# A change to a kernel

A Trainium2 kernel in Tile for eight cores. Each change is traced through the code before it is run; then its result is given, and at the end why.

## The inputs

From the reference program:

~~~python
D_MODEL = 1024
BATCH = 1
SEQ = 512
DEPTH = 1
ATT_HEADS = 8
ATT_HEAD_DIM = 64
ATT_WIDTH = ATT_HEADS * ATT_HEAD_DIM
ROPE_FRACTION_DIV = 4
ATT_ROPE_DIM = ATT_HEAD_DIM // ROPE_FRACTION_DIV
ROPE_THETA = 500000.0
IDX_HEADS = 4
IDX_DIM = 64
IDX_ROPE_DIM = IDX_DIM // ROPE_FRACTION_DIV
TOPK_MAX = 256
Q_BLOCK = 128
RET_HEADS = 4
RET_QK_DIM = 64
RET_V_DIM = 128
RET_QK_WIDTH = RET_HEADS * RET_QK_DIM
RET_V_WIDTH = RET_HEADS * RET_V_DIM
RET_CHUNK = 128
RET_THETA = 10000.0
MIX_WIDTH = ATT_WIDTH + RET_V_WIDTH
SPLITS = (ATT_WIDTH, ATT_WIDTH, ATT_WIDTH, ATT_WIDTH,
          IDX_HEADS * IDX_DIM, IDX_DIM, IDX_HEADS,
          RET_QK_WIDTH, RET_QK_WIDTH, RET_V_WIDTH, RET_V_WIDTH)
IN_WIDTH = 4 * ATT_WIDTH + IDX_HEADS * IDX_DIM + IDX_DIM + IDX_HEADS + 2 * RET_QK_WIDTH + 2 * RET_V_WIDTH
EPS = 1e-6
kernel_name = "hymba_dsa_retention_gated_layer"
_drawn_inputs = setup_float32
def setup_float32(seed: int = 0) -> dict:
    key = jax.random.key(0)
    kx, kg, kin, kout, kf = jax.random.split(key, 5)
    x = jax.random.normal(kx, (BATCH, SEQ, D_MODEL), jnp.float32)
    norm_gain = 1.0 + 0.02 * jax.random.normal(kg, (DEPTH, D_MODEL), jnp.float32)
    w_in = jax.random.normal(kin, (DEPTH, D_MODEL, IN_WIDTH), jnp.float32) * (D_MODEL ** -0.5)
    w_out = jax.random.normal(kout, (DEPTH, MIX_WIDTH, D_MODEL), jnp.float32) * (MIX_WIDTH ** -0.5)
    final_gain = 1.0 + 0.02 * jax.random.normal(kf, (D_MODEL,), jnp.float32)
    return {"x": x, "norm_gain": norm_gain, "w_in": w_in, "w_out": w_out, "final_gain": final_gain}
def setup_float32(seed=0):
    import zlib
    import numpy as np
    out = dict(_drawn_inputs(seed))
    spreads = {}
    factors = {'norm_gain': 2.987, 'final_gain': 2.874}
    for name, (base, spread) in spreads.items():
        noise = np.random.default_rng([zlib.crc32(name.encode()), seed]).standard_normal(out[name].shape)
        drawn = base * np.exp(spread * noise) if base else spread * noise
        out[name] = __import__('jax').numpy.asarray(drawn.astype(out[name].dtype))
    for name, factor in factors.items():
        out[name] = (out[name] * factor).astype(out[name].dtype)
    return out
def setup_inputs():
    return {k: jnp.asarray(v).astype(jnp.bfloat16) for k, v in setup_float32(0).items()}
~~~

## The kernel

This version passes the check below.

~~~python
import numpy as np
import ml_dtypes
import concourse.bass as bass
import concourse.tile as tile
from concourse import mybir
from concourse.libnrt import PhysicalAddress, get_dma_mask_from_physical, logical_to_physical_core_id
BF = mybir.dt.bfloat16
F32 = mybir.dt.float32
ALU = mybir.AluOpType
ACTF = mybir.ActivationFunctionType
AX = mybir.AxisListType
GROUPS = [list(range(8))]
PE, DVE, ACT = mybir.EngineType.PE, mybir.EngineType.DVE, mybir.EngineType.Activation
EPS = 1e-6
NEG = -1.0e36
def input_shard_spec():
    return {"x": (None, ("core_a", "core_b"), None)}
def _route(arm, rank):
    me = arm.logical % 8
    phys = logical_to_physical_core_id(arm.logical - me + rank, arm.node_id_4)
    pa = PhysicalAddress.from_phys(phys, node_id=arm.node_id_4)
    return me, pa, get_dma_mask_from_physical(arm.pa.phys, phys)
def _engines_from(arm, rank):
    phys = logical_to_physical_core_id(arm.logical - arm.logical % 8 + rank, arm.node_id_4)
    return bin(get_dma_mask_from_physical(phys, arm.pa.phys)).count("1")
def _tables():
    def ang(pos, half, theta):
        inv = 1.0 / (theta ** (np.arange(half, dtype=np.float64) / half))
        return pos[None, :].astype(np.float64) * inv[:, None]
    gam = 1.0 - 2.0 ** (-5.0 - np.arange(4, dtype=np.float64))
    per = np.zeros((8, 128, 1536), np.float32)
    pf = np.zeros((8, 128, 34), np.float32)
    for c in range(8):
        s = c % 2
        own = np.arange(64 * c, 64 * c + 64)
        sib = np.arange(64 * (c ^ 1), 64 * (c ^ 1) + 64)
        tok = np.concatenate([own, sib])
        a = ang(tok, 8, 500000.0)
        cosA = np.ones((128, 128)); sinA = np.zeros((128, 128))
        for h in range(2):
            cosA[h * 64:h * 64 + 8] = np.cos(a); cosA[h * 64 + 8:h * 64 + 16] = np.cos(a)
            sinA[h * 64:h * 64 + 8] = -np.sin(a); sinA[h * 64 + 8:h * 64 + 16] = np.sin(a)
        b = ang(tok, 32, 10000.0)
        c64 = np.concatenate([np.cos(b), np.cos(b)], 0)
        s64 = np.concatenate([-np.sin(b), np.sin(b)], 0)
        per[c, :, 0:128] = cosA
        ao = a[:, :64].T
        for hl in range(2):
            q = slice(hl * 64, hl * 64 + 64)
            pf[c, q, 0:8] = np.cos(ao); pf[c, q, 8:16] = np.cos(ao)
            pf[c, q, 16:24] = -np.sin(ao); pf[c, q, 24:32] = np.sin(ao)
        pf[c, :, 32] = np.tile(np.where(own + 1 < 128, 2.0 * (own + 1) - 512, -257.0), 2)
        per[c, :, 128:256] = sinA
        for hh in range(2):
            dec = (gam[2 * s + hh] ** (256.0 - tok)) * 0.125
            per[c, hh * 64:hh * 64 + 64, 256:384] = c64 * dec
            per[c, hh * 64:hh * 64 + 64, 384:512] = s64 * dec
            for blk in range(2):
                dq = gam[2 * blk + hh] ** (own - 256.0)
                per[c, hh * 64:hh * 64 + 64, 512 + blk * 64:576 + blk * 64] = c64[:, :64] * dq
                per[c, hh * 64:hh * 64 + 64, 640 + blk * 64:704 + blk * 64] = s64[:, :64] * dq
        for u in range(2):
            key = (16 * np.arange(2)[:, None, None] + 64 * np.arange(8)[None, :, None] + 32 * u
                   + np.arange(16)[None, None, :]).reshape(-1)
            tiny = ((0x0D80 - key).astype(np.uint16)).view(ml_dtypes.bfloat16).astype(np.float32)
            per[c, u * 64:u * 64 + 64, 768:1024] = np.where(key[None, :] <= own[:, None], tiny[None, :], NEG)
        for ss in range(2):
            for p in range(4):
                R = 2 * p + ss
                key = np.concatenate([64 * R + np.arange(64), 64 * (R ^ 1) + np.arange(64)])
                per[c, :, 1024 + ss * 256 + p * 64:1024 + ss * 256 + p * 64 + 64] = key[:, None] <= own[None, :]
    st = np.zeros((128, 512), np.float32)
    for h in range(2):
        for d in range(16):
            st[h * 64 + (d + 8) % 16, h * 64 + d] = 1.0
        for d in range(64):
            st[h * 64 + (d + 32) % 64, 128 + h * 64 + d] = 1.0
    st[:, 256:384] = np.eye(128)
    for r in range(128):
        st[r, 384 + r % 64] = 1.0
        st[r, 448 + r % 64] = 1.0
    return per.astype(ml_dtypes.bfloat16), st.astype(ml_dtypes.bfloat16), pf
def kernel(tc, ins, outs):
    nc = tc.nc
    x = ins["x"][0]
    w_in = ins["w_in"][0]
    w_out = ins["w_out"][0]
    gain = ins["norm_gain"]
    fgain = ins["final_gain"]
    out = outs[0][0]
    per_np, st_np, pf_np = _tables()
    per_d = nc.inline_tensor(per_np, name="per_core")
    st_d = nc.inline_tensor(st_np, name="stat_bf")
    pf_d = nc.inline_tensor(pf_np, name="per_core_f")
    pid = nc.sync.partition_id()
    s = pid % 2
    with tc.sbuf_pool(name="sb", bufs=1) as sb, tc.psum_pool(name="ps", bufs=1) as pp, \
            tc.sbuf_pool(name="wk", bufs=4) as wk, tc.manual_schedule():
        def T(shape, dt, name, pool=None, **kw):
            return (pool or sb).tile(shape, dt, name=name, **kw)
        def bank(name, tag, dt=F32, cols=512, parts=128):
            return pp.tile([parts, cols], dt, name=name, tag=tag, bufs=(3 if tag == "W" else 1))
        nc.scalar.preload_act_table(ACTF.Exp)
        x_sb = T([128, 1024], BF, "x_sb")
        nc.sync.dma_start(out=x_sb[0:64, :], in_=x[bass.ds(s * 64, 64), :])
        stat = T([128, 512], BF, "stat")
        nc.scalar.dma_start(out=stat[:], in_=st_d[:, :])
        g8 = T([8, 128], BF, "g8")
        nc.scalar.dma_start(out=g8[:], in_=gain.rearrange("o (a p) -> (o a) p", p=128))
        def wview(lo, n):
            return w_in[:, bass.ds(lo, n)].rearrange("(a p) c -> p a c", p=128)
        widx = T([128, 8, 324], BF, "widx")
        for g in range(2):
            nc.sync.dma_start(out=widx[:, g * 4:g * 4 + 4, :], in_=wview(2048, 324)[:, g * 4:g * 4 + 4, :])
        pf = T([128, 34], F32, "pf")
        nc.sync.dma_start(out=pf[:], in_=pf_d[bass.ds(pid, 1), :, :].rearrange("o p f -> (o p) f"))
        nc.sync.dma_start(out=x_sb[64:128, :], in_=x[bass.ds(64 - s * 64, 64), :])
        wk_a = T([128, 8, 256], BF, "wk_a")
        nc.sync.dma_start(out=wk_a[:], in_=wview(s * 256 + 512, 256))
        wv_a = T([128, 8, 256], BF, "wv_a")
        nc.sync.dma_start(out=wv_a[:], in_=wview(s * 256 + 1024, 256))
        per = T([128, 1536], BF, "per")
        nc.sync.dma_start(out=per[:], in_=per_d[bass.ds(pid, 1), :, :].rearrange("o p f -> (o p) f"))
        wk_r = T([128, 8, 128], BF, "wk_r")
        nc.sync.dma_start(out=wk_r[:], in_=wview(s * 128 + 2628, 128))
        wv_r = T([128, 8, 256], BF, "wv_r")
        wq_a = T([128, 8, 512], BF, "wq_a")
        wq_r = T([128, 8, 256], BF, "wq_r")
        wg = T([128, 2, 8, 256], BF, "wg")
        wo = T([128, 8, 1024], BF, "wo")
        fg = T([128, 512], BF, "fg")
        wov = w_out.rearrange("(a p) c -> p a c", p=128)
        def loads_after_ki(after):
            nc.gpsimd.tensor_copy(wv_r[0:1, 0, 0:1], after)
            nc.sync.dma_start(out=wv_r[:], in_=wview(s * 256 + 2884, 256))
            nc.sync.dma_start(out=wq_a[:], in_=wview(0, 512))
            nc.sync.dma_start(out=wq_r[:], in_=wview(2372, 256))
        def loads_after_kv(after):
            nc.gpsimd.tensor_copy(wg[0:1, 0, 0, 0:1], after)
            nc.sync.dma_start(out=wg[:, 0, :, :], in_=wview(s * 256 + 1536, 256))
            nc.sync.dma_start(out=wg[:, 1, :, :], in_=wview(s * 256 + 3396, 256))
            for hf in range(2):
                nc.sync.dma_start(out=fg[hf * 64:hf * 64 + 64, :],
                                  in_=fgain[hf * 512:hf * 512 + 512].unsqueeze(0).broadcast_to([64, 512]))
            nc.sync.dma_start(out=wo[:, 0:4, :], in_=wov[:, 0:4, :])
        def loads_after_gates(after):
            nc.gpsimd.tensor_copy(wo[0:1, 4, 0:1], after)
            nc.sync.dma_start(out=wo[:, 4:8, :], in_=wov[:, 4:8, :])
        pA, pR = stat[:, 0:128], stat[:, 128:256]
        ident = stat[:, 256:384]
        LL = stat[:, 384:512]
        IIb = stat[:, 384:448]
        cosA, sinA = per[:, 0:128], per[:, 128:256]
        cosKR, sinKR = per[:, 256:384], per[:, 384:512]
        cosQR, sinQR = per[:, 512:640], per[:, 640:768]
        ibias = per[:, 768:1024]
        maskT = per[:, 1024:1536].rearrange("q (s p r) -> q s p r", s=2, p=4)
        ki_all = T([128, 8, 2, 64], BF, "ki_all")
        kv_all = T([128, 8, 516], BF, "kv_all")
        kr_all = T([128, 8, 384], BF, "kr_all")
        fin_all = T([128, 8, 512], BF, "fin_all")
        sg = T([128, 8, 64], BF, "sg")
        warm = T([128, 512], BF, "warm")
        nc.vector.memset(warm[:], 0.0)
        nc.vector.memset(fin_all[:], 0.0)
        nc.vector.memset(sg[:], 0.0)
        mhalf = T([128, 4], F32, "mhalf")
        nc.gpsimd.memset(mhalf[:], -0.5)
        eps_c = T([128, 1], F32, "eps_c")
        nc.gpsimd.memset(eps_c[:], EPS)
        ones = T([128, 128], BF, "ones")
        nc.gpsimd.memset(ones[:], 1.0)
        qabd = T([128, 4, 128], BF, "qabd")
        nc.gpsimd.memset(qabd[:], 0.0)
        qrbd = T([128, 2, 128], BF, "qrbd")
        nc.gpsimd.memset(qrbd[:], 0.0)
        Bf = T([128, 8, 64], BF, "Bf")
        nc.gpsimd.memset(Bf[:], 0.0)
        top = T([128, 2, 64], F32, "top")
        nc.gpsimd.memset(top[:], -3.0e38)
        IIIIt = T([128, 128], F32, "IIII")
        nc.gpsimd.tensor_copy(IIIIt[:], LL)
        II, IIII = IIIIt[:, 0:64], IIIIt[:]
        swt = T([128, 128], F32, "swapf")
        for o in range(2):
            nc.gpsimd.tensor_copy(swt[:, o * 64:o * 64 + 64], ident[:, 64 - o * 64:128 - o * 64])
        swapf = swt[:]
        coll = tc.collective(replica_groups=GROUPS, shared_outs=[ki_all[:], kr_all[:], kv_all[:], sg[:], fin_all[:]], sems=6)
        cc = coll.__enter__()
        sem_ki, sem_kr, sem_kv, sem_g, *sem_f = cc.sems
        pwarm = bank("pwarm", "O")
        def keep_warm(n):
            for i in range(n):
                nc.tensor.matmul(pwarm[:], lhsT=warm[:, 0:128], rhs=warm[:], start=True, stop=True)
        keep_warm(8)
        pgt = bank("pgt", "S3", BF, 512)
        nc.tensor.transpose(pgt[:, 0:8], g8[:], ident[0:8, 0:8])
        gT = T([128, 8], F32, "gT")
        nc.vector.tensor_copy(gT[:], pgt[:, 0:8])
        xrt = [bank(f"xrt{g}", f"S{g}", BF, 512) for g in range(2)]
        for j in range(8):
            nc.tensor.transpose(xrt[j // 4][:, j % 4 * 64:j % 4 * 64 + 64], x_sb[0:64, j * 128:j * 128 + 128], ident[0:64, 0:64])
        keep_warm(3)
        junk = T([128, 1024], BF, "junk")
        ss = T([128, 1], F32, "ss")
        ms = T([128, 1], F32, "ms")
        rstd = T([128, 1], F32, "rstd")
        own, sib = slice(0, 64), slice(64, 128)
        nc.scalar.activation(junk[own, :], x_sb[own, :], ACTF.Square, accum_out=ss[own, :])
        xg = T([128, 8, 64], F32, "xg")
        uhl = T([128, 8, 2, 64], BF, "uhl")
        for g in range(2):
            q = slice(g * 4, g * 4 + 4)
            nc.vector.tensor_tensor(xg[:, q, :], xrt[g][:, 0:256].rearrange("p (a t) -> p a t", a=4),
                                    gT[:, q].unsqueeze(2).broadcast_to([128, 4, 64]), ALU.mult)
            nc.scalar.copy(uhl[:, q, 0, :], xg[:, q, :])
        nc.vector.tensor_scalar(ms[own, :], ss[own, :], 1.0 / 1024, EPS, ALU.mult, ALU.add)
        nc.gpsimd.tensor_tensor(rstd[own, :], ms[own, :], mhalf[own, 0:1], ALU.pow)
        for g in range(2):
            q = slice(g * 4, g * 4 + 4)
            nc.vector.tensor_tensor(uhl[:, q, 1, :], xg[:, q, :], uhl[:, q, 0, :], ALU.subtract)
        nc.scalar.activation(junk[sib, :], x_sb[sib, :], ACTF.Square, accum_out=ss[sib, :])
        pzk = bank("pzk", "S2")
        pzq = bank("pzq", "W")
        for a in range(8):
            w = uhl[:, a, :, :].rearrange("p h t -> p (h t)")
            nc.tensor.matmul(pzk[:, 0:68], lhsT=w, rhs=widx[:, a, 256:324], start=(a == 0), stop=(a == 7))
        for a in range(8):
            w = uhl[:, a, :, :].rearrange("p h t -> p (h t)")
            nc.tensor.matmul(pzq[:, 0:256], lhsT=w, rhs=widx[:, a, 0:256], start=(a == 0), stop=(a == 7))
        pdd = bank("pdd", "S3")
        nc.tensor.matmul(pdd[:, 0:1], lhsT=IIII[0:64, :], rhs=rstd[own, :], start=True, stop=True)
        rdd = T([128, 1], F32, "rdd")
        nc.vector.tensor_copy(rdd[:], pdd[:, 0:1])
        DII = T([128, 64], F32, "DII")
        nc.vector.tensor_scalar(DII[:], II, rdd[:], None, ALU.mult)
        def irope(z, n, nm):
            zr = T([128, n, 2, 64], F32, "zr" + nm)
            t1 = T([128, n, 16], F32, "t1" + nm)
            t2 = T([128, n, 16], F32, "t2" + nm)
            nc.vector.tensor_tensor(t1[:], z[:, :, 0:16], pf[:, 0:16].unsqueeze(1).broadcast_to([128, n, 16]), ALU.mult)
            for j in range(2):
                nc.vector.tensor_tensor(t2[:, :, j * 8:j * 8 + 8], z[:, :, 8 - j * 8:16 - j * 8],
                                        pf[:, 16 + j * 8:24 + j * 8].unsqueeze(1).broadcast_to([128, n, 8]), ALU.mult)
            for u in range(2):
                nc.scalar.copy(zr[:, :, u, 16:64], z[:, :, 16:64])
                nc.vector.tensor_tensor(zr[:, :, u, 0:16], t1[:], t2[:], ALU.add)
            return zr
        nc.vector.tensor_scalar(ms[sib, :], ss[sib, :], 1.0 / 1024, EPS, ALU.mult, ALU.add)
        nc.gpsimd.tensor_tensor(rstd[sib, :], ms[sib, :], mhalf[sib, 0:1], ALU.pow)
        keep_warm(3)
        zk_i = irope(pzk[:, 0:64].rearrange("p (h d) -> p h d", h=1), 1, "k")
        pki = bank("pki", "S0")
        nc.tensor.matmul(pki[:, 0:64], lhsT=zk_i[:, 0, :, :].rearrange("p u d -> p (u d)"), rhs=DII[:], start=True, stop=True)
        xs = T([128, 1024], BF, "xs")
        nc.vector.tensor_scalar(xs[:], x_sb[:], rstd[:], None, ALU.mult)
        zw = T([128, 4], F32, "zw")
        nc.scalar.copy(zw[:], pzk[:, 64:68])
        ki_s = T([128, 2, 64], BF, "ki_s")
        nc.scalar.copy(ki_s[:, 0, :], pki[:, 0:64])
        nc.vector.tensor_tensor(ki_s[:, 1, :], pki[:, 0:64], ki_s[:, 0, :], ALU.subtract)
        cc.remote_dma_broadcast_einops(ki_all[:], ki_s[:], remote_sem=sem_ki, repeat="R p h f -> S p R h f")
        loads_after_ki(ki_s[0:1, 1, 0:1])
        zq_i = irope(pzq[:, 0:256].rearrange("p (h d) -> p h d", h=4), 4, "q")
        uT = T([128, 8, 128], BF, "uT")
        for g in range(2):
            pt = bank(f"xt{g}", "W", BF, 512)
            for j in range(4):
                nc.tensor.transpose(pt[:, j * 128:(j + 1) * 128], xs[:, (g * 4 + j) * 128:(g * 4 + j + 1) * 128], ident)
            nc.vector.tensor_tensor(uT[:, g * 4:g * 4 + 4, :], pt[:].rearrange("p (a t) -> p a t", a=4),
                                    gT[:, g * 4:g * 4 + 4].unsqueeze(2).broadcast_to([128, 4, 128]), ALU.mult)
        keep_warm(2)
        qs = T([128, 4, 64], BF, "qs")
        for g in range(2):
            pqi = bank(f"pqi{g}", f"S{1 + 2 * g}")
            for h in range(2):
                nc.tensor.matmul(pqi[:, h * 64:h * 64 + 64], lhsT=zq_i[:, 2 * g + h, :, :].rearrange("p u d -> p (u d)"),
                                 rhs=II, start=True, stop=True)
            qf = qs[:, 2 * g:2 * g + 2, :].rearrange("p h t -> p (h t)")
            nc.scalar.copy(qf, pqi[:, 0:128])
            nc.vector.tensor_tensor(qf[64:128, :], pqi[64:128, 0:128], qf[64:128, :], ALU.subtract)
        pwi = bank("pwi", "S2")
        nc.tensor.matmul(pwi[:, 0:4], lhsT=IIII, rhs=zw[:], start=True, stop=True)
        wi = T([128, 4], F32, "wi")
        nc.vector.tensor_copy(wi[:], pwi[:, 0:4])
        cc.wait_inc(sem_ki, 16, acquire=[ki_all[:]])
        rl = T([128, 4, 256], F32, "rl")
        sc = T([128, 256], F32, "sc")
        for g in range(2):
            pss = bank(f"pss{g}", f"S{2 * g}")
            for j in range(2):
                for u in range(2):
                    for hl in range(2):
                        nc.tensor.matmul(pss[u * 64:u * 64 + 64, j * 256:j * 256 + 256], lhsT=qs[:, 2 * g + j, :],
                                         rhs=ki_all[:, :, hl, u * 32:u * 32 + 32].rearrange("q R (v i) -> q v R i", v=2), start=(hl == 0), stop=(hl == 1))
            for j in range(2):
                h = 2 * g + j
                nc.scalar.activation(rl[:, h, :], pss[:, j * 256:j * 256 + 256], ACTF.Relu)
                nc.vector.scalar_tensor_tensor(sc[:], rl[:, h, :], wi[:, h:h + 1], ibias if h == 0 else sc[:], ALU.mult, ALU.add)
        ROUNDS = 7
        scv = sc[:].rearrange("q (v k) -> q v k", v=2)
        sw = T([128, 2, 128], F32, "sw")
        for k in range(ROUNDS):
            src = scv if k == 0 else sw[:]
            for v in range(2):
                nc.vector.max(top[:, v, k * 8:k * 8 + 8], src[:, v, :])
            if k < ROUNDS - 1:
                for v in range(2):
                    nc.vector.match_replace(sw[:, v, :], top[:, v, k * 8:k * 8 + 8], src[:, v, :], -3.0e38)
        m1 = T([128, 2, 2, 32], F32, "m1")
        for j, op in enumerate((ALU.max, ALU.min)):
            nc.vector.tensor_tensor(m1[:, j, :, :].rearrange("q a b -> q (a b)"), top[:, 0, :], top[:, 1, ::-1], op)
        m2 = [T([128, 64], F32, f"m2{i}") for i in range(2)]
        for j, op in enumerate((ALU.min, ALU.max)):
            nc.vector.tensor_tensor(m2[0][:, j * 32:j * 32 + 32], m1[:, j, 0, :], m1[:, j, 1, :], op)
        cur = 0
        for st in (16, 8, 4, 2, 1):
            a = m2[cur][:].rearrange("q (n t s) -> q n t s", t=2, s=st)
            o = m2[1 - cur][:].rearrange("q (n t s) -> q n t s", t=2, s=st)
            for j, op in enumerate((ALU.max, ALU.min)):
                nc.vector.tensor_tensor(o[:, :, j, :], a[:, :, 0, :], a[:, :, 1, :], op)
            cur = 1 - cur
        mid = m2[cur]
        def b4(ap, n, w):
            return ap.unsqueeze(1).broadcast_to([128, n, w])
        full = slice(0, 128)
        halves = [slice(0, 64), slice(64, 128)]
        v3 = lambda ap, n: ap.rearrange("p (h t) -> p h t", h=n)
        def rope(eng, o_list, z, zr, cos, sin, n, w, nm):
            a1 = T([128, n, w], F32, nm + "a")
            a2 = T([128, n, w], F32, nm + "b")
            c = b4(cos, n, w) if n > 1 and len(cos.shape) == 2 else cos
            sn = b4(sin, n, w) if n > 1 and len(sin.shape) == 2 else sin
            eng.tensor_tensor(a1[:], z, c, ALU.mult)
            eng.tensor_tensor(a2[:], zr, sn, ALU.mult)
            for o, q in o_list:
                eng.tensor_tensor(o, a1[q], a2[q], ALU.add)
        def project(ps, o, w, n, rhs):
            for blk in range(n):
                for a in range(8):
                    nc.tensor.matmul(ps[:, o + blk * rhs:o + blk * rhs + rhs], lhsT=w[:, a, blk * 128:blk * 128 + 128],
                                     rhs=uT[:, a, 0:rhs], start=(a == 0), stop=(a == 7))
        def take(ps, n, scale, nm):
            z = T([128, n], BF, "z" + nm)
            nc.scalar.mul(z[:], ps, scale) if scale != 1.0 else nc.scalar.copy(z[:], ps)
            return z
        def rotate(z, n, perm, nm):
            pz = bank("pz" + nm, "W")
            nc.tensor.matmul(pz[:, 0:n], lhsT=perm, rhs=z[:], start=True, stop=True)
            zr = T([128, n], BF, "zr" + nm)
            nc.scalar.copy(zr[:], pz[:, 0:n])
            return zr
        def project_rows(ps, w):
            for a in range(8):
                nc.tensor.matmul(ps, lhsT=uT[:, a, :], rhs=w[:, a, :], start=(a == 0), stop=(a == 7))
        pay = T([128, 516], BF, "pay")
        payv = pay[:, 256:516].rearrange("p (h d) -> p h d", h=4)
        nc.gpsimd.memset(payv[:, :, 64:65], 2.0)
        pay_r = T([128, 384], BF, "pay_r")
        psk = bank("psk", "W")
        project(psk, 0, wk_a, 2, 128)
        zk = take(psk[:, 0:256], 256, 1.0, "k")
        psv = bank("psv", "W")
        project_rows(psv[:, 0:256], wv_a)
        nc.scalar.copy(payv[:, :, 0:64], psv[:, 0:256].rearrange("p (h d) -> p h d", h=4))
        zkro = rotate(zk, 256, pA, "k")
        rope(nc.gpsimd, [(v3(pay[:, 0:256], 2), full)], v3(zk[:], 2), v3(zkro[:], 2), cosA, sinA, 2, 128, "rk")
        cc.remote_dma_broadcast_einops(kv_all[:], pay[:], remote_sem=sem_kv, repeat="R p f -> S p R f")
        pskr = bank("pskr", "W")
        project(pskr, 0, wk_r, 1, 128)
        zkr = take(pskr[:, 0:128], 128, 1.0, "kr")
        psvr = bank("psvr", "W")
        project_rows(psvr[:, 0:256], wv_r)
        nc.scalar.copy(pay_r[:, 128:384], psvr[:, 0:256])
        zkrr = rotate(zkr, 128, pR, "kr")
        rope(nc.gpsimd, [(v3(pay_r[:, 0:128], 1), full)], v3(zkr[:], 1), v3(zkrr[:], 1), v3(cosKR, 1), v3(sinKR, 1), 1, 128, "rkr")
        cc.remote_dma_broadcast_einops(kr_all[:], pay_r[:], remote_sem=sem_kr, repeat="R p f -> S p R f")
        loads_after_kv(pay_r[0:1, 0:1])
        psq = bank("psq", "W")
        project(psq, 0, wq_a, 4, 64)
        zq = take(psq[:, 0:256], 256, 0.125, "q")
        psqr = bank("psqr", "W")
        project(psqr, 0, wq_r, 2, 64)
        zqr = take(psqr[:, 0:128], 128, 1.0, "qr")
        keep_warm(2)
        zqro = rotate(zq, 256, pA, "q")
        rope(nc.gpsimd, [(qabd[q, :, i * 64:i * 64 + 64], q) for i, q in enumerate(halves)], v3(zq[:], 4),
             v3(zqro[:], 4), cosA[:, 0:64], sinA[:, 0:64], 4, 64, "rq")
        zqrr = rotate(zqr, 128, pR, "qr")
        rope(nc.gpsimd, [(qrbd[q, :, i * 64:i * 64 + 64], q) for i, q in enumerate(halves)], v3(zqr[:], 2),
             v3(zqrr[:], 2), v3(cosQR, 2), v3(sinQR, 2), 2, 64, "rqr")
        gA = T([128, 2, 4, 64], BF, "gA")
        def gates(half):
            psg = bank(f"psg{half}", "W")
            project(psg, 0, wg[:, half, :, :], 2, 128)
            th = T([128, 256], F32, f"th{half}")
            nc.scalar.activation(th[:], psg[:, 0:256], ACTF.Tanh, scale=0.5)
            return psg, th
        def gate_mul(half, psg, th):
            for o in (1, 0):
                v = lambda ap: ap.rearrange("p (b o t) -> p b o t", b=2, o=2)[:, :, o, :]
                nc.vector.scalar_tensor_tensor(gA[:, o, 2 * half:2 * half + 2, :], v(th[:]), 1.0, v(psg[:, 0:256]), ALU.add, ALU.mult)
        def share_gates():
            sgv = sg[:].rearrange("p (h x b) t -> p x h b t", h=2, x=2)
            for arm in tc.SwitchCoreId([mybir.EngineType.Pool], n=128):
                me, pa, mask = _route(arm, arm.logical % 8 ^ 1)
                assert _engines_from(arm, me ^ 1) == 16
                for h in range(2):
                    cc.remote_dma(sgv[:, me % 2, h, :, :], gA[:, 1, 2 * h:2 * h + 2, :], remote_sem=sem_g, pid=pa.pnc,
                                  routing_id=pa.rid, dma_engine_mask=mask)
                nc.gpsimd.tensor_copy(sgv[:, me % 2, :, :, :], gA[:, 0, :, :].rearrange("p (h b) t -> p h b t", h=2))
            loads_after_gates(gA[0:1, 0, 0, 0:1])
            cc.wait_inc(sem_g, 32, acquire=[sg[:]])
        mixT = T([128, 8, 64], BF, "mixT")
        ST = []
        def ret_scores(sh):
            if True:
                pr = bank(f"pr{sh}", f"S{sh}")
                for p in range(4):
                    nc.tensor.matmul(pr[:, p * 128:p * 128 + 128], lhsT=kr_all[:, 2 * p + sh, 0:128], rhs=qrbd[:, sh, :],
                                     start=True, stop=True)
                st_ = T([128, 4, 2, 64], BF, f"st{sh}")
                nc.vector.tensor_tensor(st_[:], pr[:].rearrange("q (p h r) -> q p h r", p=4, h=2),
                                        maskT[:, sh, :, :].unsqueeze(2).broadcast_to([128, 4, 2, 64]), ALU.mult)
                ST.append(st_)
        def ret_values():
            pyr = bank("pyr", "W")
            for h in range(4):
                for p in range(4):
                    nc.tensor.matmul(pyr[h // 2 * 64:h // 2 * 64 + 64, h % 2 * 128:h % 2 * 128 + 128], lhsT=ST[h // 2][:, p, h % 2, :],
                                     rhs=kr_all[:, 2 * p + h // 2, 128 + (h % 2) * 128:256 + (h % 2) * 128],
                                     start=(p == 0), stop=(p == 3))
            return pyr
        def ret_norm(pyr):
            ssr = T([128, 2], F32, "ssr")
            for h in range(2):
                nc.scalar.activation(junk[:, 0:128], pyr[:, h * 128:h * 128 + 128], ACTF.Square, accum_out=ssr[:, h:h + 1])
            rr = T([128, 2], F32, "rr")
            nc.gpsimd.tensor_scalar(ssr[:], ssr[:], 4.0 / 128, 4.0 * EPS, ALU.mult, ALU.add)
            nc.gpsimd.tensor_tensor(rr[:], ssr[:], mhalf[:, 0:2], ALU.pow)
            return rr
        def ret_scale(pyr, rr):
            yr = T([128, 2, 128], BF, "yr")
            for h in range(2):
                nc.scalar.activation(yr[:, h, :], pyr[:, h * 128:h * 128 + 128], ACTF.Copy, scale=rr[:, h:h + 1])
            return yr
        def ret_mix(yr):
            pyt = bank("pyt", "W", BF, 256)
            for h in range(2):
                nc.tensor.transpose(pyt[:, h * 128:h * 128 + 128], yr[:, h, :], ident)
            nc.vector.tensor_tensor(mixT[:, 4:8, :].rearrange("p (b a) t -> p a b t", a=2),
                                    pyt[:].rearrange("p (a b t) -> p a b t", a=2, b=2), sg[:, 4:8, :].rearrange("p (b a) t -> p a b t", a=2), ALU.mult)
        kvs = kv_all[:].rearrange("q (p s) f -> q s p f", s=2)
        Bs = T([128, 8, 64], BF, "Bs")
        def start_scores(b):
            t = bank(f"S{b}", f"S{b}")
            nc.tensor.matmul(t[:], lhsT=qabd[:, b, :], rhs=kvs[:, b // 2, :, (b % 2) * 128:(b % 2) * 128 + 128],
                             start=True, stop=False)
            return t
        def start_keys(b, tag="W"):
            st = bank(f"st{b}", tag)
            for p in range(4):
                nc.tensor.matmul(st[:, p * 128:p * 128 + 128], lhsT=kvs[:, b // 2, p, (b % 2) * 128:(b % 2) * 128 + 128],
                                 rhs=qabd[:, b, :], start=(p == 0), stop=False)
            return st
        def mask(thr):
            for u in range(2):
                q = slice(u * 64, u * 64 + 64)
                nc.vector.tensor_scalar(Bf[q, :, u * 32:u * 32 + 32].rearrange("q R (v i) -> q R v i", v=2),
                                        sc[q, :].rearrange("q (v R i) -> q R v i", v=2, i=16), thr[q, :], -1.0e30,
                                        ALU.is_lt, ALU.mult)
            for o in range(2):
                nc.scalar.copy(Bs[:].rearrange("q (p o) j -> q p o j", o=2)[:, :, o, :],
                               Bf[:].rearrange("q (p o) j -> q p o j", o=2)[:, :, 1 - o, :])
        po = []
        def residual():
            po[:] = [bank("po", "O") if not po else po[0]]
            for hf in range(2):
                nc.tensor.matmul(po[0][hf * 64:hf * 64 + 64, :], lhsT=ident[:, 0:64], rhs=x_sb[:, hf * 512:hf * 512 + 512],
                                 start=True, stop=False)
        def oproj(a, stop=False):
            for hf in range(2):
                nc.tensor.matmul(po[0][hf * 64:hf * 64 + 64, :], lhsT=mixT[:, a, :], rhs=wo[:, a, hf * 512:hf * 512 + 512],
                                 start=False, stop=stop)
        bad_i = T([1, 1], mybir.dt.int32, "bad_i")
        nthr = T([128, 1], F32, "nthr")
        cs = T([128, 1], F32, "cs")
        ce = T([128, 1], F32, "ce")
        def count_signs():
            nc.scalar.mul(nthr[:], thr[:], -1.0)
            nc.scalar.activation(junk[:, 0:256], sc[:], ACTF.Sign, bias=nthr[:], accum_out=cs[:])
        def count_rows():
            pc = bank("pc", "S0")
            nc.tensor.matmul(pc[:, 0:1], lhsT=IIII, rhs=cs[:], start=True, stop=True)
            nc.vector.tensor_tensor(ce[:], pc[:, 0:1], pf[:, 32:33], ALU.subtract)
        def count_all():
            pe2 = bank("pe2", "S0")
            nc.tensor.matmul(pe2[0:1, 0:1], lhsT=ce[:], rhs=ce[:], start=True, stop=True)
            nc.vector.tensor_copy(bad_i[:], pe2[0:1, 0:1])
        def attention(S, SK, first):
            dg, PT, PY, yn = [], [], [], []
            def masked(b):
                B = (Bs if b // 2 else Bf)[:].rearrange("q R j -> q (R j)")
                nc.tensor.matmul(S[b][:], lhsT=LL, rhs=B, start=False, stop=True)
                nm = T([128, 1], F32, "nm", wk)
                nc.vector.tensor_reduce(nm[:], S[b][:], AX.X, ALU.max, negate=True)
                d = T([128, 128], BF, "dg", wk)
                (nc.gpsimd if first else nc.vector).tensor_scalar(d[:], ident, nm[:], None, ALU.mult)
                dg.append(d)
            def by_keys(b):
                B = (Bs if b // 2 else Bf)[:].rearrange("q (p o) j -> q p (o j)", o=2)
                for p in range(4):
                    nc.tensor.matmul(SK[b][:, p * 128:p * 128 + 128], lhsT=B[:, p, :], rhs=LL, start=False, stop=False)
            def expo(b):
                st = SK[b]
                for p in range(4):
                    nc.tensor.matmul(st[:, p * 128:p * 128 + 128], lhsT=ones[:], rhs=dg[b][:], start=False, stop=(p == 3))
                t = T([128, 4, 2, 64], BF, "PT", wk)
                nc.scalar.activation(t[:].rearrange("q p h r -> q (p h r)"), st[:], ACTF.Exp)
                PT.append(t)
            def values(b):
                py = bank(f"py{b}", f"S{b}")
                PY.append(py)
                for hh in range(2):
                    q = slice(hh * 64, hh * 64 + 64)
                    for p in range(4):
                        v = 256 + ((b % 2) * 2 + hh) * 65
                        nc.tensor.matmul(py[q, 0:65], lhsT=PT[b][:, p, hh, :], rhs=kvs[:, b // 2, p, v:v + 65],
                                         start=(p == 0), stop=(p == 3))
                ri = T([128, 1], F32, "ri", wk)
                nc.vector.reciprocal(ri[:], py[:, 64:65])
                t = T([128, 64], BF, "yn", wk)
                nc.vector.tensor_scalar(t[:], py[:, 0:64], ri[:], None, ALU.mult)
                yn.append(t)
                return b
            def mix(b):
                pm = PY[b][:, 128:192]
                for hh in range(2):
                    q = slice(hh * 64, hh * 64 + 64)
                    nc.tensor.matmul(pm[q, :], lhsT=yn[b][q, :], rhs=IIb[q, :], start=True, stop=True)
                nc.vector.tensor_tensor(mixT[:, b, :], pm, sg[:, b, :], ALU.mult)
            masked(0)
            masked(1)
            by_keys(0)
            masked(2)
            masked(3)
            if first:
                g0 = gates(0)
            expo(0)
            if first:
                g1 = gates(1)
                gate_mul(0, *g0)
                gate_mul(1, *g1)
                share_gates()
            SK.append(start_keys(1))
            by_keys(1)
            expo(1)
            if first:
                cc.wait_inc(sem_kr, 16, acquire=[kr_all[:]])
                ret_scores(0)
                ret_scores(1)
            SK.append(start_keys(2))
            by_keys(2)
            expo(2)
            SK.append(start_keys(3))
            by_keys(3)
            expo(3)
            values(0)
            values(1)
            if first:
                pyr = ret_values()
                rr = ret_norm(pyr)
            values(2)
            values(3)
            if first:
                yr = ret_scale(pyr, rr)
            for b in range(4):
                mix(b)
            residual()
            for a in range(3):
                oproj(a)
            if first:
                ret_mix(yr)
                count_rows()
                count_all()
            for a in range(3, 8):
                oproj(a, a == 7)
        keep_warm(9)
        psw = bank("psw", "W")
        nc.tensor.matmul(psw[:, 0:64], lhsT=swapf, rhs=mid[:], start=True, stop=True)
        cc.wait_inc(sem_kv, 16, acquire=[kv_all[:]])
        S = [start_scores(b) for b in range(4)]
        SK = [start_keys(0)]
        M = T([128, 64], F32, "M")
        nc.vector.tensor_tensor(M[:], mid[:], psw[:, 0:64][:, ::-1], ALU.max)
        thr = T([128, 1], F32, "thr")
        nc.vector.tensor_reduce(thr[:], M[:], AX.X, ALU.min)
        nc.vector.tensor_scalar(thr[:], thr[:], -1.0e35, None, ALU.max)
        mask(thr)
        count_signs()
        attention(S, SK, True)
        nc.scalar.preload_act_table(ACTF.Sqrt)
        bad = nc.values_load(bad_i[:], engines=[PE, DVE, ACT], min_val=0, max_val=1 << 30)
        with tc.If(bad > 0):
            A = T([128, 128], F32, "A")
            sa = T([128, 256], F32, "sa")
            for k in range(16):
                src = sc if k == 0 else sa
                nc.vector.max(A[:, k * 8:k * 8 + 8], src[:])
                if k < 15:
                    nc.vector.match_replace(sa[:], A[:, k * 8:k * 8 + 8], src[:], -3.0e38)
            psw2 = bank("psw2", "W")
            nc.tensor.matmul(psw2[:, 0:128], lhsT=swapf, rhs=A[:], start=True, stop=True)
            M2 = T([128, 128], F32, "M2")
            nc.vector.tensor_tensor(M2[:], A[:], psw2[:, 0:128][:, ::-1], ALU.max)
            thr2 = T([128, 1], F32, "thr2")
            nc.vector.tensor_reduce(thr2[:], M2[:], AX.X, ALU.min)
            nc.vector.tensor_scalar(thr2[:], thr2[:], -1.0e35, None, ALU.max)
            mask(thr2)
            attention([start_scores(b) for b in range(4)], [start_keys(0)], False)
            nc.scalar.preload_act_table(ACTF.Sqrt)
        hs = T([128, 1], F32, "hs")
        nc.scalar.activation(junk[:, 0:512], po[0][:], ACTF.Square, accum_out=hs[:])
        hf_ = T([128, 512], F32, "hfg")
        nc.vector.tensor_tensor(hf_[:], po[0][:], fg[:], ALU.mult)
        pss_ = bank("pfin", "W")
        nc.tensor.matmul(pss_[:, 0:1], lhsT=IIII, rhs=hs[:], start=True, stop=True)
        hm = T([128, 1], F32, "hm")
        nc.scalar.activation(hm[:], pss_[:, 0:1], ACTF.Sqrt, bias=eps_c[:], scale=1.0 / 1024)
        hr = T([128, 1], F32, "hr")
        nc.vector.reciprocal(hr[:], hm[:])
        fin = T([128, 512], BF, "fin")
        cols = [slice(0, 320), slice(320, 512)]
        nc.vector.tensor_scalar(fin[:, cols[0]], hf_[:, cols[0]], hr[:], None, ALU.mult)
        nc.scalar.activation(fin[:, cols[1]], hf_[:, cols[1]], ACTF.Copy, scale=hr[:])
        for arm in tc.SwitchCoreId([mybir.EngineType.Pool], n=128):
            me, pa, mask = _route(arm, 0)
            for c, sem in zip(cols, sem_f):
                if me:
                    cc.remote_dma(fin_all[:, me, c], fin[:, c], remote_sem=sem, pid=pa.pnc, routing_id=pa.rid, dma_engine_mask=mask)
                else:
                    cc.wait_inc(sem, sum(_engines_from(arm, r) for r in range(1, 8)), acquire=[fin_all[:, :, c]])
        coll.__exit__(None, None, None)
        ov = out.rearrange("(R r) (h f) -> h r R f", r=64, h=2)
        engs = (nc.sync, nc.scalar)
        for hf, eng in enumerate(engs):
            eng.dma_start(out=ov[hf][:, 0, :], in_=fin[hf * 64:hf * 64 + 64, :])
        for c in cols:
            for hf, eng in enumerate(engs):
                eng.dma_start(out=ov[hf][:, 1:8, c], in_=fin_all[hf * 64:hf * 64 + 64, 1:8, c])
~~~

## The check

Each version is built for the chip and then run in the instruction-level simulator with its race detector on. The run must end, and the outputs must be finite and agree with the reference within bounds. A version can fail by a data race, a semaphore race, a deadlock, NaN or inf, wrong values, a read of memory that it has not written, or a refusal by the build. The simulator fills memory that was never written with NaN and refuses most reads of bytes that still belong to an earlier tile. Tile gives a tile its slot at its first write; tiles of one tag take their slots in the order in which the code first writes them, while other ready work may be reordered; a deadlock over slots is found when the kernel is built.

## Change 1, to the kernel above

~~~diff
--- before.py
+++ after.py
@@ -142,10 +142,10 @@
             for hf in range(2):
                 nc.sync.dma_start(out=fg[hf * 64:hf * 64 + 64, :],
                                   in_=fgain[hf * 512:hf * 512 + 512].unsqueeze(0).broadcast_to([64, 512]))
-            nc.sync.dma_start(out=wo[:, 0:4, :], in_=wov[:, 0:4, :])
+            nc.sync.dma_start(out=wo[:, 0:5, :], in_=wov[:, 0:5, :])
         def loads_after_gates(after):
-            nc.gpsimd.tensor_copy(wo[0:1, 4, 0:1], after)
-            nc.sync.dma_start(out=wo[:, 4:8, :], in_=wov[:, 4:8, :])
+            nc.gpsimd.tensor_copy(wo[0:1, 5, 0:1], after)
+            nc.sync.dma_start(out=wo[:, 5:8, :], in_=wov[:, 5:8, :])
         pA, pR = stat[:, 0:128], stat[:, 128:256]
         ident = stat[:, 256:384]
         LL = stat[:, 384:512]
@@ -452,8 +452,8 @@
                                     pyt[:].rearrange("p (a b t) -> p a b t", a=2, b=2), sg[:, 4:8, :].rearrange("p (b a) t -> p a b t", a=2), ALU.mult)
         kvs = kv_all[:].rearrange("q (p s) f -> q s p f", s=2)
         Bs = T([128, 8, 64], BF, "Bs")
-        def start_scores(b):
-            t = bank(f"S{b}", f"S{b}")
+        def start_scores(b, tag=None):
+            t = bank(f"S{b}", tag or f"S{b}")
             nc.tensor.matmul(t[:], lhsT=qabd[:, b, :], rhs=kvs[:, b // 2, :, (b % 2) * 128:(b % 2) * 128 + 128],
                              start=True, stop=False)
             return t
@@ -474,14 +474,19 @@
                                Bf[:].rearrange("q (p o) j -> q p o j", o=2)[:, :, 1 - o, :])
         po = []
         def residual():
-            po[:] = [bank("po", "O") if not po else po[0]]
-            for hf in range(2):
-                nc.tensor.matmul(po[0][hf * 64:hf * 64 + 64, :], lhsT=ident[:, 0:64], rhs=x_sb[:, hf * 512:hf * 512 + 512],
-                                 start=True, stop=False)
-        def oproj(a, stop=False):
-            for hf in range(2):
-                nc.tensor.matmul(po[0][hf * 64:hf * 64 + 64, :], lhsT=mixT[:, a, :], rhs=wo[:, a, hf * 512:hf * 512 + 512],
-                                 start=False, stop=stop)
+            po[:] = po or [bank("po0", "O"), bank("po1", "S3")]
+            for c in range(2):
+                for hf in range(2):
+                    o = hf * 512 + c * 256
+                    nc.tensor.matmul(po[c][hf * 64:hf * 64 + 64, 0:256], lhsT=ident[:, 0:64], rhs=x_sb[:, o:o + 256],
+                                     start=True, stop=False)
+        def oproj(rows, last=False):
+            for c in range(2):
+                for a in rows:
+                    for hf in range(2):
+                        o = hf * 512 + c * 256
+                        nc.tensor.matmul(po[c][hf * 64:hf * 64 + 64, 0:256], lhsT=mixT[:, a, :], rhs=wo[:, a, o:o + 256],
+                                         start=False, stop=last and a == rows[-1])
         bad_i = T([1, 1], mybir.dt.int32, "bad_i")
         nthr = T([128, 1], F32, "nthr")
         cs = T([128, 1], F32, "cs")
@@ -490,16 +495,18 @@
             nc.scalar.mul(nthr[:], thr[:], -1.0)
             nc.scalar.activation(junk[:, 0:256], sc[:], ACTF.Sign, bias=nthr[:], accum_out=cs[:])
         def count_rows():
-            pc = bank("pc", "S0")
+            pc = bank("pc", "O")
             nc.tensor.matmul(pc[:, 0:1], lhsT=IIII, rhs=cs[:], start=True, stop=True)
             nc.vector.tensor_tensor(ce[:], pc[:, 0:1], pf[:, 32:33], ALU.subtract)
         def count_all():
-            pe2 = bank("pe2", "S0")
+            pe2 = bank("pe2", "O")
             nc.tensor.matmul(pe2[0:1, 0:1], lhsT=ce[:], rhs=ce[:], start=True, stop=True)
             nc.vector.tensor_copy(bad_i[:], pe2[0:1, 0:1])
         def attention(S, SK, first):
             dg, PT, PY, yn = [], [], [], []
             def masked(b):
+                if not first:
+                    S.append(start_scores(b, "W" if b == 3 else None))
                 B = (Bs if b // 2 else Bf)[:].rearrange("q R j -> q (R j)")
                 nc.tensor.matmul(S[b][:], lhsT=LL, rhs=B, start=False, stop=True)
                 nm = T([128, 1], F32, "nm", wk)
@@ -519,7 +526,7 @@
                 nc.scalar.activation(t[:].rearrange("q p h r -> q (p h r)"), st[:], ACTF.Exp)
                 PT.append(t)
             def values(b):
-                py = bank(f"py{b}", f"S{b}")
+                py = bank(f"py{b}", f"S{b}" if b < 3 else "W")
                 PY.append(py)
                 for hh in range(2):
                     q = slice(hh * 64, hh * 64 + 64)
@@ -546,45 +553,46 @@
             masked(3)
             if first:
                 g0 = gates(0)
+                count_rows()
             expo(0)
             if first:
                 g1 = gates(1)
                 gate_mul(0, *g0)
                 gate_mul(1, *g1)
                 share_gates()
+                count_all()
             SK.append(start_keys(1))
             by_keys(1)
             expo(1)
+            values(0)
+            SK.append(start_keys(2))
+            by_keys(2)
+            expo(2)
             if first:
                 cc.wait_inc(sem_kr, 16, acquire=[kr_all[:]])
                 ret_scores(0)
                 ret_scores(1)
-            SK.append(start_keys(2))
-            by_keys(2)
-            expo(2)
             SK.append(start_keys(3))
             by_keys(3)
             expo(3)
-            values(0)
             values(1)
+            values(2)
             if first:
                 pyr = ret_values()
-                rr = ret_norm(pyr)
-            values(2)
             values(3)
             if first:
+                rr = ret_norm(pyr)
+            mix(0)
+            mix(1)
+            residual()
+            mix(2)
+            mix(3)
+            if first:
                 yr = ret_scale(pyr, rr)
-            for b in range(4):
-                mix(b)
-            residual()
-            for a in range(3):
-                oproj(a)
+            oproj([0, 1, 2])
             if first:
                 ret_mix(yr)
-                count_rows()
-                count_all()
-            for a in range(3, 8):
-                oproj(a, a == 7)
+            oproj([3, 4, 5, 6, 7], True)
         keep_warm(9)
         psw = bank("psw", "W")
         nc.tensor.matmul(psw[:, 0:64], lhsT=swapf, rhs=mid[:], start=True, stop=True)
@@ -592,10 +600,9 @@
         S = [start_scores(b) for b in range(4)]
         SK = [start_keys(0)]
         M = T([128, 64], F32, "M")
-        nc.vector.tensor_tensor(M[:], mid[:], psw[:, 0:64][:, ::-1], ALU.max)
+        nc.vector.scalar_tensor_tensor(M[:], mid[:], -1.0e35, psw[:, 0:64][:, ::-1], ALU.max, ALU.max)
         thr = T([128, 1], F32, "thr")
         nc.vector.tensor_reduce(thr[:], M[:], AX.X, ALU.min)
-        nc.vector.tensor_scalar(thr[:], thr[:], -1.0e35, None, ALU.max)
         mask(thr)
         count_signs()
         attention(S, SK, True)
@@ -617,22 +624,24 @@
             nc.vector.tensor_reduce(thr2[:], M2[:], AX.X, ALU.min)
             nc.vector.tensor_scalar(thr2[:], thr2[:], -1.0e35, None, ALU.max)
             mask(thr2)
-            attention([start_scores(b) for b in range(4)], [start_keys(0)], False)
+            attention([], [start_keys(0)], False)
             nc.scalar.preload_act_table(ACTF.Sqrt)
-        hs = T([128, 1], F32, "hs")
-        nc.scalar.activation(junk[:, 0:512], po[0][:], ACTF.Square, accum_out=hs[:])
+        hs = T([128, 2], F32, "hs")
         hf_ = T([128, 512], F32, "hfg")
-        nc.vector.tensor_tensor(hf_[:], po[0][:], fg[:], ALU.mult)
         pss_ = bank("pfin", "W")
-        nc.tensor.matmul(pss_[:, 0:1], lhsT=IIII, rhs=hs[:], start=True, stop=True)
+        for c in range(2):
+            w = slice(c * 256, c * 256 + 256)
+            nc.scalar.activation(junk[:, w], po[c][:, 0:256], ACTF.Square, accum_out=hs[:, c:c + 1])
+            nc.vector.tensor_tensor(hf_[:, w], po[c][:, 0:256], fg[:, w], ALU.mult)
+            nc.tensor.matmul(pss_[:, 0:1], lhsT=IIII, rhs=hs[:, c:c + 1], start=(c == 0), stop=(c == 1))
         hm = T([128, 1], F32, "hm")
         nc.scalar.activation(hm[:], pss_[:, 0:1], ACTF.Sqrt, bias=eps_c[:], scale=1.0 / 1024)
         hr = T([128, 1], F32, "hr")
         nc.vector.reciprocal(hr[:], hm[:])
         fin = T([128, 512], BF, "fin")
-        cols = [slice(0, 320), slice(320, 512)]
-        nc.vector.tensor_scalar(fin[:, cols[0]], hf_[:, cols[0]], hr[:], None, ALU.mult)
-        nc.scalar.activation(fin[:, cols[1]], hf_[:, cols[1]], ACTF.Copy, scale=hr[:])
+        nc.vector.tensor_scalar(fin[:, 0:320], hf_[:, 0:320], hr[:], None, ALU.mult)
+        nc.scalar.activation(fin[:, 320:512], hf_[:, 320:512], ACTF.Copy, scale=hr[:])
+        cols = [slice(0, 256), slice(256, 512)]
         for arm in tc.SwitchCoreId([mybir.EngineType.Pool], n=128):
             me, pa, mask = _route(arm, 0)
             for c, sem in zip(cols, sem_f):
~~~

### Trace

1. The diff, in order.
 - `loads_after_kv` and `loads_after_gates`: the `wo` split moves from row block 4 to 5.
 - `start_scores` gains a tag argument.
 - `residual` and `oproj`: one [128,512] accumulator in tag "O" becomes two 256-column ones, `po0` in "O" and `po1` in "S3".
 - `count_rows` and `count_all`: `pc` and `pe2` move from "S0" to "O".
 - `masked` starts scores itself on the second pass; `values` puts `py3` in "W".
 - `attention`: counts move earlier, `values(0)` moves ahead of `ret_scores`, and `mix`, `residual` and `oproj` are reordered.
 - The threshold clamp folds into one `scalar_tensor_tensor`.
 - Tail: `hs` has two columns, `pss_` accumulates, and `cols` becomes 256/256.

2. `wo`: the first DMA writes blocks 0..4 and the second 5..7. The pacing copy writes `wo[0:1, 5, 0:1]`, which the second DMA overwrites. `oproj([0, 1, 2])` reads 0..2 and `oproj([3, 4, 5, 6, 7], True)` reads 3..7, so every block read has a DMA behind it.

3. Accumulators. For c=0, hf=1 the source columns are 512..767 and the target is partitions 64..127, columns 0..255 of `po0`. For c=1, hf=0 they are 256..511, into `po1`. The start flag clears a bank on the written quadrants, and the two halves lie in different quadrants, so neither clears the other. The last row, a=7, carries stop. The tail reads `po[c][:, 0:256]` into columns c*256.., matching `fg` by halves. Values agree with the old layout.

4. Tag "O", which has one slot: `pwarm`, `pc`, `pe2`, `po0`. The last `keep_warm(9)` stands before `psw`. `pc` is read into `ce`, `pe2` into `bad_i`, and `po0` starts at `residual`. Each predecessor has its last access earlier in the code, so this chain closes.

5. Tag "S3": `S3`, then `po1`. The score tile ends with the reduce in `masked(3)`. On the second pass `po1` is live, and `masked(3)` takes "W" instead. Closed.

6. Tag "W", three slots: `psw`, `st0`, `psg0`, `psg1`, `st1`, `st2`, `st3`, `pyr`, `py3`, `pyt`, `pfin`. `psg1` takes the place of `psw`, read by M. `st1` takes `st0`'s after `expo(0)`, and `st2` and `st3` take the slots of the gate banks and `st1`. `pyr`, `py3` and `pyt` can stand together, since `st3` ends at `expo(3)`. On the second pass: `psw2`, `st0`, `S3`, `st1`, and so on; `S3` ends in `masked(3)` before `st1` is needed. Closed.

7. Tag "S0", one slot. The question is whether `values(0)` now stands in front of another user. The new order on the first pass is `S0` from `start_scores(0)`, `py0` from `values(0)`, then `pr0` from `ret_scores(0)`: `pr = bank(f"pr{sh}", f"S{sh}")`. `py0` does not end in `values`. `mix` takes `pm = PY[b][:, 128:192]`, writes it with two matmuls, and `nc.vector.tensor_tensor(mixT[:, b, :], pm, sg[:, b, :], ALU.mult)` reads it.

8. Position of that last use: `mix(0)` is called after `ret_scores(0)`, `ret_scores(1)`, `expo(3)`, `values(1)`, `values(2)`, `ret_values()`, `values(3)` and `ret_norm`. So the first `pr0` matmul needs the single S0 slot, while the `py0` holding it still awaits two PE matmuls written later on the same engine. In the old order `ret_scores(0)` came before `values(0)`: `pr0` was read by its mask multiply and freed before `py0` was written, and `pc` came after `mix(0)`.

9. Could the two `mix(0)` matmuls run ahead? Their data are `yn[0]`, `IIb` and then `sg` for the DVE multiply, none produced from `pr0`. So the cycle exists if PE keeps code order. The body is opened under `tc.manual_schedule()`, whose name says that the written order is the schedule. A walk of the other tags in the old code (steps 4 to 6, and the early S0..S3 uses such as `pgt` then `pdd`, `xrt0` then `pki`, `pzk` then `pwi`) finds every predecessor's last access before its successor's first write, so the old code gives no instance of being saved by reordering. With code order, `pr0` waits for `py0` to be released, `py0` waits for `mix(0)`, and `mix(0)` sits behind `pr0` in the PE queue. The Trainium skill's TensorE page says matmuls start and complete in program order, with only LDWEIGHTS pulled ahead, so the chip itself gives no escape.

10. Tag "S1", for comparison: `S1`, `pr1`, `py1`. `ret_scores(1)` precedes `values(1)`, and `pr1` ends in its DVE multiply, so no cycle forms there. "S2": `S2`, then `py2`, with `mix(2)` its end. Clean.

11. Clamp: `max(max(mid, -1e35), psw)`, then a min over columns, equals clamping the minimum, since max distributes over min. One PSUM tensor input is legal for the Vector engine by the skill's PSUM page. `count_signs` still reads `thr`, written by the reduce.

12. Counts: `cs` is written by `count_signs` before `attention`; `ce` and `bad_i` follow. `values_load` comes later. Nothing is unwritten.

13. Tail: `hs[:, c:c + 1]` is written by `accum_out` before its matmul; start at c=0 and stop at c=1 sum both halves. `fin[:, 0:320]` comes from DVE and 320..511 from ACT; the column group 256..511 depends on both writers. The receive waits use the same `cols` slices, and the semaphore counts, summed from `_engines_from`, are unchanged.

14. Weighing: all arithmetic and the other tags close. The S0 order in steps 7 to 9 is the one fault, met while building the first pass. It is certain if PE follows the written order and escapable only if the scheduler lifts `mix(0)` over the blocked `pr0`. The forecast is a slot deadlock.

Verdict before the run: it deadlocks (chance of passing: 17 in 100).

### Result

The version deadlocked.

~~~text
concourse.bass_interp.DeadlockException: Deadlock detected!
Tile pr0_1080 (needed by I-1081, InstMatmult from kernel.py::420) is waiting for a slot of tag 'S0' of pool 'ps' (bufs=1); all of that tag's slots are held by py0_1051.
If the tiles on a line above must be live at the same time, raise bufs= for their tag or give some of them another tag.
Core 0, ins I-1082, InstMatmult from kernel.py::420 deadlocked waiting for instruction I-1081, InstMatmult from kernel.py::420 to start in instruction I-1082
Core 0, ins I-1083, InstMatmult from kernel.py::420 deadlocked waiting for instruction I-1082, InstMatmult from kernel.py::420 to start in instruction I-1083
Core 0, ins I-1086, InstTensorTensor from kernel.py::423 deadlocked waiting for instruction I-1083, InstMatmult from kernel.py::420 to complete in instruction I-1086
Core 0, ins I-1086, InstTensorTensor from kernel.py::423 deadlocked waiting for instruction I-1082, InstMatmult from kernel.py::420 to complete in instruction I-1086
Core 0, ins I-1086, InstTensorTensor from kernel.py::423 deadlocked waiting for instruction I-1081, Inst
~~~

## Trying a fix

Steps 7 to 9 found this fault. In the message, pr0_1080, first written by I-1081, waits for S0's single slot held by py0_1051, whose release is `mix(0)`. Tag "S3" is idle between `masked(3)` and `residual`, so pr0 belongs there; pr1 keeps "S1" before py1.

~~~diff
--- before.py
+++ after.py
@@ -416,5 +416,5 @@
         def ret_scores(sh):
             if True:
-                pr = bank(f"pr{sh}", f"S{sh}")
+                pr = bank(f"pr{sh}", f"S{3 - 2 * sh}")
                 for p in range(4):
                     nc.tensor.matmul(pr[:, p * 128:p * 128 + 128], lhsT=kr_all[:, 2 * p + sh, 0:128], rhs=qrbd[:, sh, :],
~~~

The S0 chain becomes S0, py0, and the S3 chain becomes S3, pr0, po1: the reduce in `masked(3)` frees the slot for pr0, and the mask multiply frees it before `residual`. The early `values(0)` stays, and the bank count stays at eight. The second pass calls no `ret_scores`. The main risk is a fault in the reordered second half that the deadlock hid; a recount of tags "W" and "O" finds none. Chance of passing: 88 in 100.

The patched version passed the check.

The run confirms that with `pr0` in "S3" the build ends and the checked outputs hold; the patched version was not run on a chip. The patch cures the fault: `py0` keeps "S0" until `mix(0)`, and no part of the change is given up. It ties `pr0` to the reduce in `masked(3)`, and `po1` to the multiply that reads `pr0`. By the same rule, calling `ret_scores(0)` before `values(0)` would also do, since the mask multiply would free "S0" first; that order was not run.

## Why change 1 failed

The deciding rule is that the one slot of a tag stays with a tile until that tile's last use, in whichever helper it stands. It comes from the code, `bufs=(3 if tag == "W" else 1)`, and from the message. That `mix(0)` is this last use is read from the code. Before the change, the order of the calls protected these lines: `ret_scores(0)` stood before `values(0)`.

On a chip. The build stops while the instructions are being ordered, so no program exists and nothing reaches a chip.

The trace in hindsight. The forecast was right, and by the real cause. Steps 7 and 8 decided it. One slip in step 9: "A walk of the other tags in the old code (steps 4 to 6". Those steps walk the changed order (`pc` and `po0` in "O", `po1` in "S3", `py3` in "W"). The finding does not rest on it.

Step 9 also guesses from the name of `tc.manual_schedule()` that written order holds. The message, with S0's slot still held by py0_1051, agrees, and settles step 14's doubt whether `mix(0)` could be lifted over `pr0`: it was not. The patched version passes with the written order of the calls unchanged and only the tag of `pr0` moved, which fits.

To carry over. When a change moves a tile's first write earlier, or its last use later, among users of a one-slot tag, find that tile's last use, including later helpers that reuse a slice of it, as `mix` does with `PY[b][:, 128:192]`, and check that it does not depend on the first write of the next tile of the tag, by data or by standing behind it in the queue of one engine. In straight code, outside a `tc.If` or a loop, a last use written before that first write is safe.
